# A change to a kernel

A Trainium2 kernel in Tile for eight cores. Each change is traced through the code before it is run; then its result is given, and at the end why.

## The inputs

From the reference program:

~~~python
D_MODEL = 1024
BATCH = 1
SEQ = 512
DEPTH = 1
HEAD_DIM = 64
ATT_Q_HEADS = 8
ATT_KV_HEADS = 2
ATT_GROUP = ATT_Q_HEADS // ATT_KV_HEADS
WINDOW = 128
ROPE_THETA = 10000.0
SGU_HEADS = 8
SGU_CHUNK = 128
ATT_WIDTH = ATT_Q_HEADS * HEAD_DIM
KV_WIDTH = ATT_KV_HEADS * HEAD_DIM
SGU_WIDTH = SGU_HEADS * HEAD_DIM
MIX_WIDTH = ATT_WIDTH + SGU_WIDTH
IN_COLS = ATT_WIDTH + 2 * KV_WIDTH + 2 * SGU_WIDTH
SPLITS = (ATT_WIDTH, ATT_WIDTH + KV_WIDTH, ATT_WIDTH + 2 * KV_WIDTH,
          ATT_WIDTH + 2 * KV_WIDTH + SGU_WIDTH)
PEER_HEADS = 8
PEER_N_KEYS = 128
PEER_N_EXPERTS = PEER_N_KEYS * PEER_N_KEYS
PEER_TOPK = 16
PEER_QDIM = 256
PEER_TOKEN_BLOCK = 128
EPS = 1e-6
kernel_name = "hybrid_sgu_swa_sink_peer_block"
_drawn_inputs = setup_float32
def setup_float32(seed: int = 0) -> dict:
    key = jax.random.key(0)
    ks = jax.random.split(key, 24)
    f32 = jnp.float32
    L, D = DEPTH, D_MODEL
    nrm = lambda k, shape, s: jax.random.normal(k, shape, f32) * s
    gain = lambda k, shape: 1.0 + 0.05 * jax.random.normal(k, shape, f32)
    return {
        "x": jax.random.normal(ks[0], (BATCH, SEQ, D), f32),
        "c": jax.random.normal(ks[1], (BATCH, D), f32),
        "w_ada": nrm(ks[2], (L, D, 6 * D), 0.5 * D ** -0.5),
        "b_ada": nrm(ks[3], (L, 6 * D), 0.02),
        "g_pre_mix": gain(ks[4], (L, D)),
        "g_post_mix": gain(ks[5], (L, D)),
        "g_pre_ffn": gain(ks[6], (L, D)),
        "g_post_ffn": gain(ks[7], (L, D)),
        "w_in": nrm(ks[8], (L, D, IN_COLS), D ** -0.5),
        "w_s": nrm(ks[9], (L, SGU_HEADS, SGU_CHUNK, SGU_CHUNK), SGU_CHUNK ** -0.5),
        "b_s": 1.0 + nrm(ks[10], (L, SGU_HEADS, SGU_CHUNK), 0.02),
        "sgu_ln_g": gain(ks[11], (L, SGU_HEADS, HEAD_DIM)),
        "sgu_ln_b": nrm(ks[12], (L, SGU_HEADS, HEAD_DIM), 0.02),
        "sinks": nrm(ks[13], (L, ATT_Q_HEADS), 0.5),
        "g_att_out": gain(ks[14], (L, ATT_WIDTH)),
        "g_sgu_out": gain(ks[15], (L, SGU_WIDTH)),
        "w_out": nrm(ks[16], (L, MIX_WIDTH, D), MIX_WIDTH ** -0.5),
        "w_query": nrm(ks[17], (L, D, PEER_HEADS * PEER_QDIM), D ** -0.5),
        "sub_keys": nrm(ks[18], (L, PEER_HEADS, 2, PEER_N_KEYS, PEER_QDIM // 2), (PEER_QDIM // 2) ** -0.5),
        "expert_down": nrm(ks[19], (L, PEER_N_EXPERTS, D), D ** -0.5),
        "expert_up": nrm(ks[20], (L, PEER_N_EXPERTS, D), PEER_HEADS ** -0.5),
    }
def setup_float32(seed=0):
    import zlib
    import numpy as np
    out = dict(_drawn_inputs(seed))
    spreads = {}
    factors = {'g_post_ffn': 4.131, 'b_s': 3.058, 'sgu_ln_b': 3.895, 'sinks': 7.413}
    for name, (base, spread) in spreads.items():
        noise = np.random.default_rng([zlib.crc32(name.encode()), seed]).standard_normal(out[name].shape)
        drawn = base * np.exp(spread * noise) if base else spread * noise
        out[name] = __import__('jax').numpy.asarray(drawn.astype(out[name].dtype))
    for name, factor in factors.items():
        out[name] = (out[name] * factor).astype(out[name].dtype)
    return out
def setup_inputs():
    return {k: jnp.asarray(v).astype(jnp.bfloat16) for k, v in setup_float32(0).items()}
~~~

## The kernel

This version passes the check below.

~~~python
import numpy as np
from contextlib import ExitStack
import concourse.bass as bass
from concourse import mybir
from concourse.kernels.custom_comms.mesh import tile_mesh_allgather_device, tile_mesh_alltoall_device
BF = mybir.dt.bfloat16
F32 = mybir.dt.float32
F16 = mybir.dt.float16
U32 = mybir.dt.uint32
ALU = mybir.AluOpType
AF = mybir.ActivationFunctionType
AX = mybir.AxisListType
ET = mybir.EngineType
GRP = [list(range(8))]
EPS = 1e-6
def input_shard_spec():
    e = ("core_a", "core_b", "hbm")
    return {
        "w_ada": (None, e, None),
        "c": (None, e),
        "w_s": (None, e, None, None),
        "b_s": (None, e, None),
        "sgu_ln_g": (None, e, None),
        "sgu_ln_b": (None, e, None),
        "sinks": (None, e),
        "expert_down": (None, e, None),
        "expert_up": (None, e, None),
    }
def _const_f32():
    inv = 10000.0 ** (-np.arange(32, dtype=np.float32) / 32)
    ang = np.arange(512, dtype=np.float32)[:, None] * inv[None, :].astype(np.float32)
    cs = np.stack([np.cos(ang), np.sin(ang)], 1).astype(np.float32)
    return cs.reshape(4, 128, 2, 32).transpose(1, 2, 0, 3).reshape(128, 256)
def _const_bf():
    ident = np.eye(128, dtype=np.float32)
    iota = np.broadcast_to(np.arange(128, dtype=np.float32), (128, 128))
    q = np.arange(128)[:, None]
    k = np.arange(256)[None, :] - 128
    diff = q - k
    valid = (diff >= 0) & (diff < 128)
    m1 = np.where(valid, 0.0, -1e30)
    m0 = np.where(valid & (k >= 0), 0.0, -1e30)
    triu = (np.arange(128)[:, None] <= np.arange(128)[None, :]).astype(np.float32)
    bones = np.zeros((128, 128), np.float32)
    bones[:64, :64] = 1.0 / 512
    bones[64:, 64:] = 1.0 / 512
    ones = np.full((128, 128), 1.0 / 1024, np.float32)
    sel = np.zeros((128, 16), np.float32)
    sel[np.arange(128), np.arange(128) % 16] = 1.0
    return np.concatenate([ident, iota, triu, bones, ones, sel, m0, m1], axis=1)
def kernel(tc, ins, outs):
    with tc.manual_schedule(engines={ET.PE, ET.Activation, ET.DVE, ET.SP}):
        _body(tc, ins, outs)
def _body(tc, ins, outs):
    import ml_dtypes
    nc = tc.nc
    V, S, P, T = nc.vector, nc.scalar, nc.gpsimd, nc.tensor
    SP = nc.sync
    cf_d = nc.inline_tensor(_const_f32(), name="cf_tab")
    cb_d = nc.inline_tensor(_const_bf().astype(ml_dtypes.bfloat16), name="cb_tab")
    e1d = nc.dram_tensor("e1d", [8, 64, 128], F32)
    NM2 = 11
    NW4 = 22
    with ExitStack() as ctx:
        cp = ctx.enter_context(tc.sbuf_pool(name="cp", bufs=1))
        wp = ctx.enter_context(tc.sbuf_pool(name="wp", bufs=1))
        pt = ctx.enter_context(tc.psum_pool(name="pt", bufs=2))
        pb = ctx.enter_context(tc.psum_pool(name="pb", bufs=2))
        mctx = ExitStack()
        pm = mctx.enter_context(tc.psum_pool(name="pm", bufs=1))
        def w4(shape, dt, name):
            return wp.tile(shape, dt, name=name, tag="w4", bufs=NW4)
        def m2(shape, dt, name):
            return wp.tile(shape, dt, name=name, tag="m2", bufs=NM2)
        def m1_(shape, dt, name):
            return wp.tile(shape, dt, name=name, tag="m1", bufs=7)
        def bank(shape, dt=F32, name="bk"):
            return pb.tile(shape, dt, name=name, tag="b")
        def tbank(shape, dt=F32, name="tk"):
            return pt.tile(shape, dt, name=name, tag="t")
        gtile = cp.tile([1, 16], F32, name="gtile")
        gate_n = [0]
        def gate(src):
            j = gate_n[0]
            gate_n[0] += 1
            SP.dma_start(out=gtile[0:1, j:j + 1], in_=src)
        pid = SP.partition_id()
        vpid = V.partition_id()
        NCB = 128 * 5 + 16 + 512
        rows = cp.tile([96, 128], BF, name="rows")
        cb = cp.tile([128, NCB], BF, name="cb")
        cf = cp.tile([128, 256], F32, name="cf")
        wadv = ins["w_ada"][0]
        cpt = cp.tile([128, 1], BF, name="cpt")
        S.dma_start(out=cpt[:], in_=ins["c"][0].unsqueeze(1))
        wada1 = w4([128, 2048], BF, "wada1")
        SP.dma_start(out=wada1[:], in_=wadv[:, 0:2048])
        SP.dma_start(out=cb[:], in_=cb_d[:])
        xv = ins["x"][0].rearrange("(b p) d -> p b d", p=128)
        xt = []
        for b2 in range(2):
            t = w4([128, 2, 1024], BF, f"x{b2}")
            S.dma_start(out=t[:], in_=xv[:, 2 * b2:2 * b2 + 2, :])
            xt += [t[:, 0], t[:, 1]]
        S.dma_start(out=rows[0:48, :], in_=ins["b_ada"][0].rearrange("(r c) -> r c", c=128))
        win = wp.tile([128, 8, 320], BF, name="win")
        wv = ins["w_in"][0].rearrange("(k p) c -> p k c", p=128)
        for j, b in enumerate((0, 512, 640, 768, 1280)):
            off = (pid // 4) * 64 + b if j in (1, 2) else pid * 64 + b
            SP.dma_start(out=win[:, :, j * 64:(j + 1) * 64], in_=wv[:, :, bass.ds(off, 64)])
        for i, nm in enumerate(("g_pre_mix", "g_post_mix", "g_pre_ffn", "g_post_ffn")):
            P.dma_start(out=rows[48 + 8 * i:56 + 8 * i, :], in_=ins[nm][0].rearrange("(r c) -> r c", c=128))
        P.dma_start(out=rows[80:88, 0:64], in_=ins["g_att_out"][0].rearrange("(r c) -> r c", c=64))
        P.dma_start(out=rows[80:88, 64:128], in_=ins["g_sgu_out"][0].rearrange("(r c) -> r c", c=64))
        SP.dma_start(out=cf[:], in_=cf_d[:])
        wsn = cp.tile([128, 128], BF, name="wsn")
        SP.dma_start(out=wsn[:], in_=ins["w_s"][0, 0])
        bs_b = cp.tile([128, 1], BF, name="bs_b")
        SP.dma_start(out=bs_b[:], in_=ins["b_s"][0, 0].unsqueeze(1))
        lng = cp.tile([128, 64], BF, name="lng")
        lnb = cp.tile([128, 64], BF, name="lnb")
        snk_b = cp.tile([128, 1], BF, name="snk_b")
        SP.dma_start(out=lng[:], in_=ins["sgu_ln_g"][0].to_broadcast([128, 64]))
        SP.dma_start(out=lnb[:], in_=ins["sgu_ln_b"][0].to_broadcast([128, 64]))
        SP.dma_start(out=snk_b[:], in_=ins["sinks"][:, :].to_broadcast([128, 1]))
        identb = cb[:, 0:128]
        iota = cb[:, 128:256]
        triu = cb[:, 256:384]
        bones = cb[:, 384:512]
        onesb = cb[:, 512:640]
        sel16 = cb[:, 640:656]
        mask0 = cb[:, 656:912]
        mask1 = cb[:, 912:1168]
        epst = cp.tile([128, 1], F32, name="epst")
        mh = cp.tile([128, 4], F32, name="mh")
        dm = cp.tile([128, 2], F32, name="dm")
        V.memset(epst[:], EPS)
        V.memset(mh[:], -0.5)
        V.memset(dm[:, 0:1], 1.0)
        def preload(func):
            S.activation(dm[:, 1:2], dm[:, 0:1], func)
        ce = cp.tile([128, 1], F32, name="ce")
        ca = cp.tile([128, 1], F32, name="ca")
        cc = cp.tile([128, 2], F16, name="cc")
        preload(AF.Exp)
        S.activation(ce[:], cpt[:], AF.Exp, scale=-1.0)
        preload(AF.Gelu)
        V.tensor_scalar(ce[:], ce[:], 1.0, None, op0=ALU.add)
        V.reciprocal(ce[:], ce[:])
        V.tensor_tensor(out=ca[:], in0=ce[:], in1=cpt[:], op=ALU.mult)
        V.tensor_copy(cc[:, 0:1], ca[:])
        V.tensor_tensor(out=cc[:, 1:2], in0=ca[:], in1=cc[:, 0:1], op=ALU.subtract)
        def ada(w, n, nm):
            pm_ = tbank([128, n, 2], name="pmod" + nm)
            for f in range(n):
                T.matmul(pm_[:, f, :], lhsT=w[f // 16][:, f % 16 * 128:(f % 16 + 1) * 128], rhs=cc[:], start=True, stop=True)
            mine = cp.tile([128, n], F32, name="mymod" + nm)
            V.tensor_reduce(mine[:], pm_[:], axis=AX.X, op=ALU.add)
            allm = cp.tile([128, 8, n], F32, name="modg" + nm)
            tile_mesh_allgather_device(tc, allm[:], mine[:], "R P F -> S P R F", replica_groups=GRP, stream="ada" + nm)
            return allm, mine
        modg1, mine1 = ada([wada1], 16, "1")
        gate(mine1[0:1, 0:1])
        edv = ins["expert_down"][0].rearrange("(i j) d -> j i d", j=128)
        ed_st = {}
        def ld_ed(i2):
            ed_st[i2] = w4([128, 2, 1024], BF, f"ed{i2}")
            for a in range(2):
                SP.dma_start(out=ed_st[i2][:, a, :], in_=edv[:, 2 * i2 + a, :])
        edT = {}
        fillq = list(range(16))
        def fill(n, eng):
            for _ in range(n):
                i = fillq.pop(0)
                if i % 2 == 0:
                    edT[i // 2] = w4([128, 2, 8, 128], BF, f"edT{i // 2}")
                p8 = tbank([128, 8, 128], BF, name=f"pe{i}")
                for k in range(8):
                    T.transpose(p8[:, k, :], ed_st[i // 2][:, i % 2, k * 128:(k + 1) * 128], identb)
                d = edT[i // 2][:, i % 2]
                if eng == "V":
                    V.tensor_copy(d, p8[:])
                else:
                    S.copy(d, p8[:])
        ld_ed(0)
        ld_ed(1)
        wada2 = []
        for q in range(2):
            t = w4([128, 2048], BF, f"wada2{q}")
            SP.dma_start(out=t[:], in_=wadv[:, 2048 + q * 2048:4096 + q * 2048])
            wada2.append(t)
        ld_ed(2)
        ld_ed(3)
        wo = []
        for h2_ in range(4):
            t = w4([128, 2, 1024], BF, f"wo{h2_}")
            for a in range(2):
                SP.dma_start(out=t[a * 64:(a + 1) * 64, :, :],
                             in_=ins["w_out"][0][a * 512 + h2_ * 128:a * 512 + h2_ * 128 + 128, :].rearrange("(h p) d -> p h d", p=64))
            wo.append(t)
        ld_ed(4)
        xT = []
        for half in range(2):
            xT.append(w4([128, 4, 512], BF, f"xT{half}"))
        ss = cp.tile([128, 4], F32, name="ss")
        identf = cp.tile([128, 128], F32, name="identf")
        identh = cp.tile([128, 128], F16, name="identh")
        ii = cp.tile([128, 64], F32, name="ii")
        P.tensor_copy(identh[:], identb)
        P.tensor_copy(identf[:], identb)
        P.tensor_tensor(out=ii[:], in0=identb[:, 0:64], in1=identb[:, 64:128], op=ALU.add)
        junk = m2([128, 1024], BF, "junk")
        for b in range(4):
            S.activation(junk[:], xt[b], AF.Square, accum_out=ss[:, b:b + 1])
            p8 = tbank([128, 8, 128], BF, name=f"px{b}")
            for k in range(8):
                T.transpose(p8[:, k, :], xt[b][:, k * 128:(k + 1) * 128], identb)
            V.tensor_copy(xT[0][:, :, b * 128:(b + 1) * 128], p8[:, 0:4, :])
            V.tensor_copy(xT[1][:, :, b * 128:(b + 1) * 128], p8[:, 4:8, :])
        ps = tbank([128, 88], BF, name="pv")
        T.transpose(ps[:], rows[0:88, :], identb[0:88, 0:88])
        vT = cp.tile([128, 88], F32, name="vT")
        V.tensor_copy(vT[:], ps[:])
        gpm, gqm, gpf, gqf, gout = (vT[:, 48 + 8 * i:56 + 8 * i] for i in range(5))
        msq = cp.tile([128, 4], F32, name="msq")
        r = cp.tile([128, 4], F32, name="r")
        V.tensor_scalar(msq[:], ss[:], 1.0 / 1024, EPS, op0=ALU.mult, op1=ALU.add)
        P.tensor_tensor(out=r[:], in0=msq[:], in1=mh[:], op=ALU.pow)
        ctr = cp.tile([128, 4, 32], F32, name="ctr")
        strr = cp.tile([128, 4, 32], F32, name="strr")
        P.tensor_tensor(out=ctr[:], in0=cf[:, 0:128].rearrange("p (b f) -> p b f", b=4), in1=r[:].unsqueeze(2).to_broadcast([128, 4, 32]), op=ALU.mult)
        P.tensor_tensor(out=strr[:], in0=cf[:, 128:256].rearrange("p (b f) -> p b f", b=4), in1=r[:].unsqueeze(2).to_broadcast([128, 4, 32]), op=ALU.mult)
        mod1 = cp.tile([128, 16], F32, name="mod1")
        V.tensor_reduce(mod1[:], modg1[:].rearrange("p r f -> p f r"), axis=AX.X, op=ALU.add)
        V.tensor_tensor(out=mod1[:], in0=mod1[:], in1=vT[:, 0:16], op=ALU.add)
        sh1, sc1 = mod1[:, 0:8], mod1[:, 8:16]
        a1 = cp.tile([128, 8], F32, name="a1")
        V.scalar_tensor_tensor(a1[:], sc1, 1.0, gpm, op0=ALU.add, op1=ALU.mult)
        wd = wp.tile([128, 8, 320], F16, name="wd")
        shh = cp.tile([128, 8, 2], F16, name="shh")
        for k in range(8):
            if k in (2, 5):
                S.activation(wd[:, k, :], win[:, k, :], AF.Copy, scale=a1[:, k:k + 1])
            else:
                V.tensor_scalar(wd[:, k, :], win[:, k, :], a1[:, k:k + 1], None, op0=ALU.mult)
        V.tensor_copy(shh[:], sh1.unsqueeze(2).to_broadcast([128, 8, 2]))
        rin = cp.tile([128, 4], F32, name="rin")
        rin2 = cp.tile([128, 4, 2], F16, name="rin2")
        V.tensor_tensor(out=rin[:], in0=msq[:], in1=r[:], op=ALU.mult)
        V.tensor_copy(rin2[:, :, 0], rin[:])
        V.tensor_tensor(out=rin2[:, :, 1], in0=rin[:], in1=rin2[:, :, 0], op=ALU.subtract)
        pp = pm.tile([128, 4, 512], F32, name="pp")
        def proj(k):
            for b in range(4):
                T.matmul(pp[:, b, 0:320], lhsT=xT[k // 4][:, k % 4, b * 128:(b + 1) * 128], rhs=wd[:, k, :], start=(k == 0), stop=False)
        for k in range(5):
            proj(k)
        pbias = bank([2, 320], name="pbias")
        for k in range(8):
            T.matmul(pbias[:], lhsT=shh[:, k, :], rhs=win[:, k, :], start=(k == 0), stop=(k == 7))
        prr = bank([2, 4, 128], F16, name="prr")
        for b in range(4):
            T.transpose(prr[:, b, :], rin2[:, b, :], identh[:])
        bias2 = cp.tile([2, 320], F16, name="bias2")
        S.copy(bias2[:], pbias[:])
        rrow = cp.tile([2, 4, 128], F16, name="rrow")
        V.tensor_copy(rrow[:], prr[:])
        for k in range(5, 8):
            proj(k)
        for b in range(4):
            T.matmul(pp[:, b, 0:320], lhsT=rrow[:, b, :], rhs=bias2[:], start=False, stop=True)
        t1 = m2([128, 4, 4, 32], F32, "t1")
        t2 = m2([128, 4, 4, 32], F32, "t2")
        qk16 = m1_([128, 4, 128], F16, "qk16")
        def cw_(t, n):
            return t[:].unsqueeze(2).to_broadcast([128, 4, n, 32])
        pq4 = pp[:, :, 0:128].rearrange("p b (g f) -> p b g f", f=32)
        pqa = pp[:, :, 0:128].rearrange("p b (h a f) -> p b h a f", h=2, a=2)
        t1a = t1[:].rearrange("p b (h a) f -> p b h a f", h=2)
        t2a = t2[:].rearrange("p b (h a) f -> p b h a f", h=2)
        qka = qk16[:].rearrange("p b (h a f) -> p b h a f", h=2, a=2)
        V.tensor_tensor(out=t1[:], in0=pq4, in1=cw_(ctr, 4), op=ALU.mult)
        V.tensor_tensor(out=t2[:], in0=pq4, in1=cw_(strr, 4), op=ALU.mult)
        V.tensor_tensor(out=qka[:, :, :, 0, :], in0=t1a[:, :, :, 0, :], in1=t2a[:, :, :, 1, :], op=ALU.subtract)
        V.tensor_tensor(out=qka[:, :, :, 1, :], in0=t1a[:, :, :, 1, :], in1=t2a[:, :, :, 0, :], op=ALU.add)
        uv = m2([128, 4, 128], F32, "uv")
        v16 = m1_([128, 4, 64], F16, "v16")
        for b in range(4):
            S.activation(uv[:, b, :], pp[:, b, 192:320], AF.Gelu, scale=r[:, b:b + 1])
        for b in range(4):
            S.activation(v16[:, b, :], pp[:, b, 128:192], AF.Copy, scale=r[:, b:b + 1])
        preload(AF.Exp)
        p1 = tbank([128, 128], BF, name="pws")
        T.transpose(p1[:], wsn[:], identb)
        fill(1, "S")
        pqk = bank([64, 2, 4, 128], F16, name="pqk")
        for a in range(2):
            for b in range(4):
                T.transpose(pqk[:, a, b, :], qk16[:, b, a * 64:(a + 1) * 64], identh[:])
        qT = m1_([64, 4, 128], F16, "qT")
        kT = wp.tile([64, 5, 128], F16, name="kT")
        P.memset(kT[:, 0, :], 0.0)
        S.activation(qT[:], pqk[:, 0], AF.Copy, scale=0.125)
        V.tensor_copy(kT[:, 1:5, :], pqk[:, 1])
        mv = cp.tile([128, 4, 2], F32, name="mv")
        bst = cp.tile([128, 4, 6], F32, name="bst")
        for b in range(4):
            V.bn_stats(bst[:, b, :], uv[:, b, 64:128])
        for b in range(4):
            V.bn_aggr(mv[:, b, :], bst[:, b, :])
        snk = cp.tile([128, 1], F32, name="snk")
        V.tensor_copy(snk[:], snk_b[:])
        rs = cp.tile([128, 4], F32, name="rs")
        P.tensor_scalar(rs[:], mv[:, :, 1], EPS, None, op0=ALU.add)
        P.tensor_tensor(out=rs[:], in0=rs[:], in1=mh[:], op=ALU.pow)
        vn = m1_([128, 4, 64], F32, "vn")
        vn16 = m1_([128, 4, 64], F16, "vn16")
        P.tensor_tensor(out=vn[:], in0=uv[:, :, 64:128], in1=mv[:, :, 0:1].to_broadcast([128, 4, 64]), op=ALU.subtract)
        P.tensor_tensor(out=vn[:], in0=vn[:], in1=rs[:].unsqueeze(2).to_broadcast([128, 4, 64]), op=ALU.mult)
        P.tensor_tensor(out=vn[:], in0=vn[:], in1=lng[:].unsqueeze(1).to_broadcast([128, 4, 64]), op=ALU.mult)
        P.tensor_tensor(out=vn16[:], in0=vn[:], in1=lnb[:].unsqueeze(1).to_broadcast([128, 4, 64]), op=ALU.add)
        p16 = m2([128, 4, 256], F16, "p16")
        den = cp.tile([128, 4], F32, name="den")
        negm = cp.tile([128, 4], F32, name="negm")
        mx = cp.tile([128, 4], F32, name="mx")
        psc = []
        for pr in range(2):
            t = bank([128, 2, 256], name=f"psc{pr}")
            psc.append(t)
            for a in range(2):
                b = pr * 2 + a
                T.matmul(t[:, a, :], lhsT=identb, rhs=(mask0 if b == 0 else mask1), start=True, stop=False)
                T.matmul(t[:, a, :], lhsT=qT[:, b, :], rhs=kT[:, b:b + 2, :].rearrange("p a b -> p (a b)"), start=False, stop=True)
        for pr in range(2):
            V.tensor_reduce(mx[:, 2 * pr:2 * pr + 2], psc[pr][:], axis=AX.X, op=ALU.max)
            V.tensor_scalar(negm[:, 2 * pr:2 * pr + 2], mx[:, 2 * pr:2 * pr + 2], snk[:], -1.0, op0=ALU.max, op1=ALU.mult)
            for a in range(2):
                b = pr * 2 + a
                S.activation(p16[:, b, :], psc[pr][:, a, :], AF.Exp, bias=negm[:, b:b + 1], accum_out=den[:, b:b + 1])
        sk_e = cp.tile([128, 4], F32, name="sk_e")
        S.activation(sk_e[:], negm[:], AF.Exp, bias=snk[:])
        bs = cp.tile([128, 1], F32, name="bs")
        V.tensor_copy(bs[:], bs_b[:])
        wsT = cp.tile([128, 128], BF, name="wsT")
        V.tensor_tensor(out=wsT[:], in0=p1[:], in1=triu, op=ALU.mult)
        fill(3, "V")
        rden = cp.tile([128, 4], F32, name="rden")
        ppt = bank([128, 8, 128], F16, name="ppt")
        for b in range(4):
            for a in range(2):
                if b == 0 and a == 0:
                    continue
                T.transpose(ppt[:, 2 * b + a, :], p16[:, b, a * 128:(a + 1) * 128], identh[:])
        pT = m2([128, 8, 128], F16, "pT")
        V.tensor_copy(pT[:, 1:4, :], ppt[:, 1:4, :])
        S.copy(pT[:, 4:8, :], ppt[:, 4:8, :])
        V.tensor_tensor(out=rden[:], in0=den[:], in1=sk_e[:], op=ALU.add)
        V.reciprocal(rden[:], rden[:])
        pmx = tbank([128, 4, 64], name="pmx")
        T.matmul(pmx[:].rearrange("p a b -> p (a b)"), lhsT=wsT[:], rhs=vn16[:].rearrange("p a b -> p (a b)"), start=True, stop=True)
        patt = bank([128, 4, 64], name="patt")
        for b in range(4):
            T.matmul(patt[:, b, :], lhsT=pT[:, 2 * b + 1, :], rhs=v16[:, b, :], start=True, stop=(b == 0))
            if b:
                T.matmul(patt[:, b, :], lhsT=pT[:, 2 * b, :], rhs=v16[:, b - 1, :], start=False, stop=True)
        as_ = m2([128, 4, 128], F32, "as_")
        V.scalar_tensor_tensor(as_[:, :, 64:128], pmx[:], bs[:], uv[:, :, 0:64], op0=ALU.add, op1=ALU.mult)
        V.tensor_tensor(out=as_[:, :, 0:64], in0=patt[:], in1=rden[:].unsqueeze(2).to_broadcast([128, 4, 64]), op=ALU.mult)
        modg2, mine2 = ada(wada2, 32, "2")
        pas = bank([128, 4, 128], name="pas")
        for b in range(4):
            T.transpose(pas[:, b, :], as_[:, b, :], identf[:])
        ysend = m2([128, 8, 64], F32, "ysend")
        S.copy(ysend[:].rearrange("p s (b t) -> p s b t", b=4), pas[:].rearrange("p b (s t) -> p s b t", s=8))
        preload(AF.Sqrt)
        yT = m2([128, 8, 64], F32, "yT")
        tile_mesh_alltoall_device(tc, yT[:], ysend[:], replica_groups=GRP, stream="mix")
        mctx.close()
        pc = ctx.enter_context(tc.psum_pool(name="pc", bufs=4))
        def cbank(shape, dt=F32, name="bk"):
            return pc.tile(shape, dt, name=name, tag="c")
        gate(yT[0:1, 0, 0:1])
        wq = []
        wqv = ins["w_query"][0].rearrange("(k p) c -> p k c", p=128)
        def ld_wq(k):
            t = w4([128, 2048], BF, f"wq{k}")
            for a in range(2):
                SP.dma_start(out=t[:, a * 1024:(a + 1) * 1024], in_=wqv[:, k, a * 1024:(a + 1) * 1024])
            wq.append(t)
        ld_ed(5)
        ld_ed(6)
        ld_ed(7)
        ld_wq(0)
        ld_wq(1)
        sk = w4([128, 16, 128], BF, "sk")
        SP.dma_start(out=sk[:], in_=ins["sub_keys"][0].rearrange("h p n d -> (h p n) d").rearrange("(q r) d -> q r d", r=16))
        def bc(v, w=64):
            return v.unsqueeze(2).to_broadcast([128, 8, w])
        def norm_sq(src, name, w=64):
            sq = wp.tile([128, 8, w], BF, name="sq" + name, tag="sq", bufs=2)
            S.activation(sq[:], src, AF.Square)
            return sq
        def norm_sum(sq, ones_l, name, w=64):
            pss = tbank([128, w], name="pss" + name)
            for k in range(8):
                T.matmul(pss[:], lhsT=ones_l, rhs=sq[:, k, :], start=(k == 0), stop=(k == 7))
            rt = cp.tile([128, w], F32, name="rt" + name)
            S.activation(rt[:], pss[:], AF.Sqrt, bias=epst[:])
            V.reciprocal(rt[:], rt[:])
            return rt[:].unsqueeze(1).to_broadcast([128, 8, w])
        fill(2, "V")
        fill(2, "S")
        mod2 = cp.tile([128, 32], F32, name="mod2")
        V.tensor_reduce(mod2[:], modg2[:].rearrange("p r f -> p f r"), axis=AX.X, op=ALU.add)
        V.tensor_tensor(out=mod2[:], in0=mod2[:], in1=vT[:, 16:48], op=ALU.add)
        gt1, sh2, sc2, gt2 = (mod2[:, 8 * i:8 * i + 8] for i in range(4))
        a2 = cp.tile([128, 8], F32, name="a2")
        V.scalar_tensor_tensor(a2[:], sc2, 1.0, gpf, op0=ALU.add, op1=ALU.mult)
        gg1 = cp.tile([128, 8], F32, name="gg1")
        V.tensor_tensor(out=gg1[:], in0=gt1, in1=gqm, op=ALU.mult)
        gg2 = cp.tile([128, 8], F32, name="gg2")
        V.tensor_tensor(out=gg2[:], in0=gt2, in1=gqf, op=ALU.mult)
        xoT = cp.tile([128, 8, 64], F32, name="xoT")
        for half in range(2):
            V.tensor_copy(xoT[:, half * 4:half * 4 + 4, :].rearrange("p k (b t) -> p k b t", b=4),
                          xT[half][:].rearrange("p k (b q) -> p k b q", b=4)[:, :, :, bass.ds(vpid * 16, 16)])
        sq = norm_sq(yT[:], "y")
        yg = m2([128, 8, 64], F32, "yg")
        V.tensor_tensor(out=yg[:], in0=yT[:], in1=bc(gout), op=ALU.mult)
        rr = norm_sum(sq, bones, "y")
        yh = m1_([128, 8, 64], F16, "yh")
        V.tensor_tensor(out=yh[:], in0=yg[:], in1=rr, op=ALU.mult)
        fill(1, "S")
        pw = cbank([128, 8, 64], name="pw")
        for dc in range(8):
            for h in range(8):
                T.matmul(pw[:, dc, :], lhsT=wo[h // 2][:, h % 2, dc * 128:(dc + 1) * 128], rhs=yh[:, h, :], start=(h == 0), stop=(h == 7))
        sq = norm_sq(pw[:], "w")
        y1 = m2([128, 8, 64], F32, "y1")
        V.tensor_tensor(out=y1[:], in0=pw[:], in1=bc(gg1[:]), op=ALU.mult)
        rr = norm_sum(sq, onesb, "w")
        fill(1, "S")
        V.tensor_tensor(out=y1[:], in0=y1[:], in1=rr, op=ALU.mult)
        x1 = m2([128, 8, 64], F32, "x1")
        V.tensor_tensor(out=x1[:], in0=y1[:], in1=xoT[:], op=ALU.add)
        sq = norm_sq(x1[:], "x")
        h2 = m2([128, 8, 64], F32, "h2")
        V.tensor_tensor(out=h2[:], in0=x1[:], in1=bc(a2[:]), op=ALU.mult)
        rr = norm_sum(sq, onesb, "x")
        V.tensor_tensor(out=h2[:], in0=h2[:], in1=rr, op=ALU.mult)
        h2h = m1_([128, 8, 64], F16, "h2h")
        h2l = m1_([128, 8, 64], F16, "h2l")
        V.tensor_tensor(out=h2h[:], in0=h2[:], in1=bc(sh2), op=ALU.add)
        h2a = wp.tile([128, 8, 512], F16, name="h2a")
        tile_mesh_allgather_device(tc, h2a[:], h2h[:].rearrange("p a b -> p (a b)"), "R P F -> S P R F", replica_groups=GRP, stream="h2")
        V.tensor_tensor(out=h2[:], in0=h2[:], in1=bc(sh2), op=ALU.add)
        V.tensor_tensor(out=h2l[:], in0=h2[:], in1=h2h[:], op=ALU.subtract)
        preload(AF.Gelu)
        for k in range(2, 8):
            ld_wq(k)
        fill(len(fillq), "S")
        skT = wp.tile([128, 16, 128], BF, name="skT")
        for g in range(2):
            p8 = tbank([128, 8, 128], BF, name=f"psk{g}")
            for k in range(8):
                T.transpose(p8[:, k, :], sk[:, g * 8 + k, :], identb)
            S.copy(skT[:].rearrange("p h (a r) -> p r (h a)", r=16)[:, g * 8:(g + 1) * 8, :], p8[:])
        pq = [bank([128, 8, 64], name=f"pq{g}") for g in range(2)]
        def qk_(k):
            for part in (h2h, h2l):
                for hp in range(16):
                    T.matmul(pq[hp // 8][:, hp % 8, :], lhsT=wq[k][:, hp * 128:(hp + 1) * 128], rhs=part[:, k, :],
                             start=(k == 0 and part is h2h and hp % 8 == 0), stop=(k == 7 and part is h2l and hp % 8 == 7))
        AT = wp.tile([128, 16, 512], BF, name="AT")
        def expA(i):
            pa = cbank([128, 512], name=f"pa{i}")
            for k in range(8):
                T.matmul(pa[:].rearrange("p (r t) -> p r t", r=8), lhsT=edT[i // 2][:, i % 2, k, :], rhs=h2a[:, :, k * 64:(k + 1) * 64], start=(k == 0), stop=(k == 7))
            S.activation(AT[:, i, :], pa[:], AF.Gelu)
        for k in range(5):
            qk_(k)
        expA(0)
        expA(1)
        for k in range(5, 8):
            qk_(k)
        qh = m2([128, 16, 64], F16, "qh")
        ql = m2([128, 16, 64], F16, "ql")
        sS = wp.tile([128, 4, 2, 128], F32, name="sS")
        for g in range(2):
            V.tensor_copy(qh[:, g * 8:(g + 1) * 8, :], pq[g][:])
            V.tensor_tensor(out=ql[:, g * 8:(g + 1) * 8, :], in0=pq[g][:], in1=qh[:, g * 8:(g + 1) * 8, :], op=ALU.subtract)
        expA(2)
        for g in range(2):
            pS = tbank([128, 2, 2, 128], name=f"pS{g}")
            for tl in range(2):
                for hh in range(2):
                    h = 2 * (2 * g + tl) + hh
                    for p in range(2):
                        T.matmul(pS[hh * 64:(hh + 1) * 64, tl, p, :], lhsT=qh[:, 2 * h + p, :], rhs=skT[:, 2 * h + p, :], start=True, stop=False)
                        T.matmul(pS[hh * 64:(hh + 1) * 64, tl, p, :], lhsT=ql[:, 2 * h + p, :], rhs=skT[:, 2 * h + p, :], start=False, stop=True)
            V.tensor_copy(sS[:, 2 * g:2 * g + 2], pS[:])
        eu = []
        euv = ins["expert_up"][0].rearrange("(i j) d -> j i d", j=128)
        def ld_eu(i2):
            t = w4([128, 2, 1024], BF, f"eu{i2}")
            SP.dma_start(out=t[:], in_=euv[:, 2 * i2:2 * i2 + 2, :])
            eu.append(t)
        m0 = cp.tile([128, 4, 16], F32, name="m0")
        m1 = cp.tile([128, 4, 16], F32, name="m1")
        ix = cp.tile([128, 4, 16], U32, name="ix")
        nm1 = cp.tile([128, 4], F32, name="nm1")
        s2 = m2([128, 4, 128], F32, "s2")
        e1s = m2([128, 4, 128], F32, "e1s")
        for tl in range(4):
            V.max(m1[:, tl, 0:8], sS[:, tl, 1, :])
        V.tensor_scalar(nm1[:], m1[:, :, 0], -1.0, None, op0=ALU.mult)
        for tl in range(4):
            S.activation(e1s[:, tl, :], sS[:, tl, 1, :], AF.Exp, bias=nm1[:, tl:tl + 1])
        ld_eu(0)
        ld_eu(1)
        for hh in range(2):
            SP.dma_start(out=e1d[hh * 4:hh * 4 + 4].rearrange("l t n -> t l n"), in_=e1s[hh * 64:hh * 64 + 64])
        ld_eu(2)
        ld_eu(3)
        e1b = {}
        def ld_e1b(c):
            e1b[c] = wp.tile([128, 16, 128], F32, name=f"e1b{c}", tag="e1b", bufs=2)
            SP.dma_start(out=e1b[c][:], in_=e1d[:, c * 16:c * 16 + 16, :].rearrange("a t n -> a (t n)").unsqueeze(1).to_broadcast([8, 16, 2048]))
        ld_e1b(0)
        ld_eu(4)
        ld_e1b(1)
        for i2 in range(5, 8):
            ld_eu(i2)
        for tl in range(4):
            V.match_replace(s2[:, tl, :], m1[:, tl, 0:8], sS[:, tl, 1, :], -1e30)
            V.max(m1[:, tl, 8:16], s2[:, tl, :])
        for i in range(3, 8):
            expA(i)
        for tl in range(4):
            V.max(m0[:, tl, 0:8], sS[:, tl, 0, :])
        for tl in range(4):
            V.match_replace(s2[:, tl, :], m0[:, tl, 0:8], sS[:, tl, 0, :], -1e30)
        for tl in range(4):
            V.max(m0[:, tl, 8:16], s2[:, tl, :])
        for tl in range(4):
            V.max_index(ix[:, tl, 0:8], m0[:, tl, 0:8], sS[:, tl, 0, :])
        for tl in range(4):
            V.max_index(ix[:, tl, 8:16], m0[:, tl, 8:16], s2[:, tl, :])
        m0s = cp.tile([128, 4, 16], F32, name="m0s")
        m1s = cp.tile([128, 4, 16], F32, name="m1s")
        V.tensor_tensor(out=m0s[:], in0=m0[:], in1=m0[:, :, 0:1].to_broadcast([128, 4, 16]), op=ALU.subtract)
        V.tensor_tensor(out=m1s[:], in0=m1[:], in1=m1[:, :, 0:1].to_broadcast([128, 4, 16]), op=ALU.subtract)
        cand = cp.tile([128, 4, 54], F32, name="cand")
        off = 0
        for a, b, n in ((0, 1, 16), (1, 2, 8), (2, 4, 5), (4, 8, 3), (8, 16, 1)):
            sz = (b - a) * n
            V.tensor_tensor(out=cand[:, :, off:off + sz].rearrange("p t (a n) -> p t a n", n=n),
                            in0=m0s[:, :, a:b].unsqueeze(3).to_broadcast([128, 4, b - a, n]),
                            in1=m1s[:, :, 0:n].unsqueeze(2).to_broadcast([128, 4, b - a, n]), op=ALU.add)
            off += sz
        ctop = cp.tile([128, 4, 24], F32, name="ctop")
        cw = cp.tile([128, 4, 54], F32, name="cw")
        for tl in range(4):
            V.max(ctop[:, tl, 0:8], cand[:, tl, :])
        for tl in range(4):
            V.match_replace(cw[:, tl, :], ctop[:, tl, 0:8], cand[:, tl, :], -1e30)
        for tl in range(4):
            V.max(ctop[:, tl, 8:16], cw[:, tl, :])
        for tl in range(4):
            V.match_replace(cw[:, tl, :], ctop[:, tl, 8:16], cw[:, tl, :], -1e30)
        for tl in range(4):
            V.max(ctop[:, tl, 16:24], cw[:, tl, :])
        q3 = cp.tile([128, 3, 4, 16], F32, name="q3")
        pre = cp.tile([128, 3, 4, 16], F32, name="pre")
        mid = cp.tile([128, 4], F32, name="mid")
        V.tensor_tensor(out=mid[:], in0=ctop[:, :, 15], in1=ctop[:, :, 16], op=ALU.add)
        V.tensor_copy(pre[:, 1], ctop[:, :, 0:16])
        V.scalar_tensor_tensor(pre[:, 0], mid[:].unsqueeze(2).to_broadcast([128, 4, 16]), 0.5, m0s[:], op0=ALU.mult, op1=ALU.subtract)
        V.tensor_copy(pre[:, 2], m0s[:])
        V.scalar_tensor_tensor(pre[:, 0], m1s[:, :, 15:16].to_broadcast([128, 4, 16]), 1.0 + 1e-5, pre[:, 0], op0=ALU.mult, op1=ALU.max)
        V.tensor_copy(q3[:, 2], ix[:])
        ex = cp.tile([128, 3, 4, 16], F32, name="ex")
        S.activation(ex[:], pre[:], AF.Exp)
        preload(AF.Gelu)
        zz = cp.tile([128, 4], F32, name="zz")
        V.tensor_reduce(zz[:], ex[:, 1], axis=AX.X, op=ALU.add)
        V.tensor_copy(q3[:, 0], ex[:, 0])
        V.reciprocal(zz[:], zz[:])
        V.tensor_tensor(out=q3[:, 1], in0=ex[:, 2], in1=zz[:].unsqueeze(2).to_broadcast([128, 4, 16]), op=ALU.mult)
        for i in range(8, 10):
            expA(i)
        ptk = tbank([128, 3, 64], name="ptk")
        for a in range(3):
            for hh in range(2):
                q = slice(hh * 64, hh * 64 + 64)
                T.matmul(ptk[q, a, :], lhsT=q3[q, a].rearrange("p t k -> p (t k)"), rhs=ii[q, :], start=True, stop=True)
        tk = cp.tile([128, 3, 64], F32, name="tkT")
        V.tensor_copy(tk[:], ptk[:])
        Rt, oht, grt = {}, {}, {}
        def gate_ops(c):
            Rt[c] = w4([128, 16, 128], BF, f"R{c}")
            oht[c] = w4([128, 16, 128], BF, f"oh{c}")
            for t in range(16):
                tt = c * 16 + t
                V.scalar_tensor_tensor(Rt[c][:, t, :], e1b[c][:, t, :], tk[:, 0, tt:tt + 1], e1b[c][:, t, :], op0=ALU.is_ge, op1=ALU.mult)
                (P if t % 4 == 3 else V).tensor_scalar(oht[c][:, t, :], iota, tk[:, 2, tt:tt + 1], tk[:, 1, tt:tt + 1], op0=ALU.is_equal, op1=ALU.mult)
        def gate_mm(c):
            gs = w4([128, 8, 16, 16], BF, f"gs{c}")
            for q4 in range(4):
                pg = bank([128, 4, 128], name=f"pg{c}{q4}")
                for t in range(4):
                    T.matmul(pg[:, t, :], lhsT=Rt[c][:, q4 * 4 + t, :], rhs=oht[c][:, q4 * 4 + t, :], start=True, stop=True)
                S.copy(gs[:].rearrange("p s i t -> p (s i) t")[:, :, q4 * 4:q4 * 4 + 4], pg[:].rearrange("p t i -> p i t"))
            grt[c] = w4([128, 8, 16, 16], BF, f"gr{c}")
            tile_mesh_alltoall_device(tc, grt[c][:].rearrange("p s i t -> p s (i t)"), gs[:].rearrange("p s i t -> p s (i t)"), replica_groups=GRP, stream=f"g{c % 2}")
        gat, yrt, y2t, obt, rrt, sqt, pzt, oat = {}, {}, {}, {}, {}, {}, {}, {}
        def ga_op(c):
            gat[c] = w4([128, 16, 8, 16], BF, f"ga{c}")
            V.tensor_tensor(out=gat[c][:], in0=grt[c][:].rearrange("p r i t -> p i r t"),
                            in1=AT[:].rearrange("p i (r t) -> p i r t", r=8)[:, :, :, c * 16:(c + 1) * 16], op=ALU.mult)
        def experts(c, hooks):
            py = [cbank([128, 512], name=f"py{c}{hf}") for hf in range(2)]
            for i in range(16):
                for hf in range(2):
                    T.matmul(py[hf][:], lhsT=gat[c][:, i].rearrange("p r t -> p (r t)"), rhs=eu[i // 2][:, i % 2, hf * 512:(hf + 1) * 512],
                             start=(i == 0), stop=(i == 15))
                if i in hooks:
                    hooks[i]()
            yb = m2([128, 1024], BF, f"yb{c}")
            S.copy(yb[:, 0:512], py[0][:])
            V.tensor_copy(yb[:, 512:1024], py[1][:])
            yrt[c] = m2([128, 1024], BF, f"yr{c}")
            tile_mesh_alltoall_device(tc, yrt[c][:], yb[:], "R (S t) d -> S (R t) d", replica_groups=GRP, stream=f"y{c % 2}")
        def fin1(c):
            pz = tbank([128, 8, 16], name=f"pz{c}")
            pzt[c] = pz
            for dc in range(8):
                T.matmul(pz[:, dc, :], lhsT=yrt[c][:, dc * 128:(dc + 1) * 128], rhs=sel16, start=True, stop=True)
            sqt[c] = norm_sq(pz[:], f"f{c}", 16)
            y2t[c] = wp.tile([128, 8, 16], F32, name=f"y2{c}", tag="y2", bufs=2)
            V.tensor_tensor(out=y2t[c][:], in0=pz[:], in1=bc(gg2[:], 16), op=ALU.mult)
        def fin2(c):
            rr = norm_sum(sqt[c], onesb, f"f{c}", 16)
            V.tensor_tensor(out=y2t[c][:], in0=y2t[c][:], in1=rr, op=ALU.mult)
            ob = wp.tile([128, 8, 16], BF, name=f"ob{c}", tag="ob", bufs=2)
            V.tensor_tensor(out=ob[:], in0=y2t[c][:], in1=x1[:, :, c * 16:(c + 1) * 16], op=ALU.add)
            oat[c] = m2([128, 8, 8, 16], BF, f"oa{c}")
            tile_mesh_allgather_device(tc, oat[c][:], ob[:], "R P K T -> S P K R T", replica_groups=GRP, stream=f"o{c % 2}")
        def fin3(c):
            osb = m2([128, 1024], BF, f"osb{c}")
            po = tbank([128, 8, 128], BF, name=f"po{c}")
            for k in range(8):
                T.transpose(po[:, k, :], oat[c][:, k].rearrange("p r t -> p (r t)"), identb)
            V.tensor_copy(osb[:], po[:].rearrange("p a b -> p (a b)"))
            SP.dma_start(out=outs[0][0, c * 128:(c + 1) * 128, :], in_=osb[:])
        gate_ops(0)
        for i in range(10, 15):
            expA(i)
        gate_mm(0)
        gate_ops(1)
        ld_e1b(2)
        expA(15)
        preload(AF.Sqrt)
        gate_mm(1)
        ga_op(0)
        experts(0, {})
        ld_e1b(3)
        gate_ops(2)
        gate_mm(2)
        ga_op(1)
        gate_ops(3)
        experts(1, {6: lambda: fin1(0), 10: lambda: fin2(0)})
        gate_mm(3)
        ga_op(2)
        experts(2, {2: lambda: fin3(0), 6: lambda: fin1(1), 10: lambda: fin2(1)})
        ga_op(3)
        experts(3, {2: lambda: fin3(1), 6: lambda: fin1(2), 10: lambda: fin2(2)})
        fin3(2)
        fin1(3)
        fin2(3)
        fin3(3)
~~~

## The check

Each version is built for the chip and then run in the instruction-level simulator with its race detector on. The run must end, and the outputs must be finite and agree with the reference within bounds. A version can fail by a data race, a semaphore race, a deadlock, NaN or inf, wrong values, a read of memory that it has not written, or a refusal by the build. The simulator fills memory that was never written with NaN and refuses most reads of bytes that still belong to an earlier tile. Tile gives a tile its slot at its first write; tiles of one tag take their slots in the order in which the code first writes them, while other ready work may be reordered; a deadlock over slots is found when the kernel is built.

## Change 1, to the kernel above

~~~diff
--- before.py
+++ after.py
@@ -59,8 +59,8 @@
     cf_d = nc.inline_tensor(_const_f32(), name="cf_tab")
     cb_d = nc.inline_tensor(_const_bf().astype(ml_dtypes.bfloat16), name="cb_tab")
     e1d = nc.dram_tensor("e1d", [8, 64, 128], F32)
-    NM2 = 11
-    NW4 = 22
+    NM2 = 10
+    NW4 = 24
     with ExitStack() as ctx:
         cp = ctx.enter_context(tc.sbuf_pool(name="cp", bufs=1))
         wp = ctx.enter_context(tc.sbuf_pool(name="wp", bufs=1))
@@ -92,10 +92,10 @@
         cf = cp.tile([128, 256], F32, name="cf")
         wadv = ins["w_ada"][0]
         cpt = cp.tile([128, 1], BF, name="cpt")
+        wada1 = w4([128, 2048], BF, "wada1")
+        S.dma_start(out=wada1[:], in_=wadv[:, 0:2048])
         S.dma_start(out=cpt[:], in_=ins["c"][0].unsqueeze(1))
-        wada1 = w4([128, 2048], BF, "wada1")
-        SP.dma_start(out=wada1[:], in_=wadv[:, 0:2048])
-        SP.dma_start(out=cb[:], in_=cb_d[:])
+        S.dma_start(out=cb[:, 0:656], in_=cb_d[:, 0:656])
         xv = ins["x"][0].rearrange("(b p) d -> p b d", p=128)
         xt = []
         for b2 in range(2):
@@ -113,6 +113,7 @@
         P.dma_start(out=rows[80:88, 0:64], in_=ins["g_att_out"][0].rearrange("(r c) -> r c", c=64))
         P.dma_start(out=rows[80:88, 64:128], in_=ins["g_sgu_out"][0].rearrange("(r c) -> r c", c=64))
         SP.dma_start(out=cf[:], in_=cf_d[:])
+        SP.dma_start(out=cb[:, 656:1168], in_=cb_d[:, 656:1168])
         wsn = cp.tile([128, 128], BF, name="wsn")
         SP.dma_start(out=wsn[:], in_=ins["w_s"][0, 0])
         bs_b = cp.tile([128, 1], BF, name="bs_b")
@@ -139,6 +140,12 @@
         V.memset(dm[:, 0:1], 1.0)
         def preload(func):
             S.activation(dm[:, 1:2], dm[:, 0:1], func)
+        wz = cp.tile([128, 512], BF, name="wz")
+        V.memset(wz[:], 0.0)
+        def warm(n):
+            t = bank([128, 512], name="warm")
+            for _ in range(n):
+                T.matmul(t[:], lhsT=wz[:, 0:128], rhs=wz[:], start=True, stop=True)
         ce = cp.tile([128, 1], F32, name="ce")
         ca = cp.tile([128, 1], F32, name="ca")
         cc = cp.tile([128, 2], F16, name="cc")
@@ -159,7 +166,9 @@
             allm = cp.tile([128, 8, n], F32, name="modg" + nm)
             tile_mesh_allgather_device(tc, allm[:], mine[:], "R P F -> S P R F", replica_groups=GRP, stream="ada" + nm)
             return allm, mine
+        warm(4)
         modg1, mine1 = ada([wada1], 16, "1")
+        warm(3)
         gate(mine1[0:1, 0:1])
         edv = ins["expert_down"][0].rearrange("(i j) d -> j i d", j=128)
         ed_st = {}
@@ -199,6 +208,8 @@
                              in_=ins["w_out"][0][a * 512 + h2_ * 128:a * 512 + h2_ * 128 + 128, :].rearrange("(h p) d -> p h d", p=64))
             wo.append(t)
         ld_ed(4)
+        ld_ed(5)
+        ld_ed(6)
         xT = []
         for half in range(2):
             xT.append(w4([128, 4, 512], BF, f"xT{half}"))
@@ -253,6 +264,7 @@
         def proj(k):
             for b in range(4):
                 T.matmul(pp[:, b, 0:320], lhsT=xT[k // 4][:, k % 4, b * 128:(b + 1) * 128], rhs=wd[:, k, :], start=(k == 0), stop=False)
+        warm(2)
         for k in range(5):
             proj(k)
         pbias = bank([2, 320], name="pbias")
@@ -287,21 +299,21 @@
         v16 = m1_([128, 4, 64], F16, "v16")
         for b in range(4):
             S.activation(uv[:, b, :], pp[:, b, 192:320], AF.Gelu, scale=r[:, b:b + 1])
-        for b in range(4):
-            S.activation(v16[:, b, :], pp[:, b, 128:192], AF.Copy, scale=r[:, b:b + 1])
-        preload(AF.Exp)
         p1 = tbank([128, 128], BF, name="pws")
         T.transpose(p1[:], wsn[:], identb)
-        fill(1, "S")
-        pqk = bank([64, 2, 4, 128], F16, name="pqk")
+        modg2, mine2 = ada(wada2, 32, "2")
+        pqk = [bank([64, 4, 128], F16, name=f"pqk{a}") for a in range(2)]
         for a in range(2):
             for b in range(4):
-                T.transpose(pqk[:, a, b, :], qk16[:, b, a * 64:(a + 1) * 64], identh[:])
+                T.transpose(pqk[a][:, b, :], qk16[:, b, a * 64:(a + 1) * 64], identh[:])
         qT = m1_([64, 4, 128], F16, "qT")
         kT = wp.tile([64, 5, 128], F16, name="kT")
         P.memset(kT[:, 0, :], 0.0)
-        S.activation(qT[:], pqk[:, 0], AF.Copy, scale=0.125)
-        V.tensor_copy(kT[:, 1:5, :], pqk[:, 1])
+        S.activation(qT[:], pqk[0][:], AF.Copy, scale=0.125)
+        V.tensor_copy(kT[:, 1:5, :], pqk[1][:])
+        for b in range(4):
+            S.activation(v16[:, b, :], pp[:, b, 128:192], AF.Copy, scale=r[:, b:b + 1])
+        preload(AF.Exp)
         mv = cp.tile([128, 4, 2], F32, name="mv")
         bst = cp.tile([128, 4, 6], F32, name="bst")
         for b in range(4):
@@ -345,15 +357,15 @@
         V.tensor_tensor(out=wsT[:], in0=p1[:], in1=triu, op=ALU.mult)
         fill(3, "V")
         rden = cp.tile([128, 4], F32, name="rden")
-        ppt = bank([128, 8, 128], F16, name="ppt")
+        ppt = [bank([128, 4, 128], F16, name=f"ppt{a}") for a in range(2)]
         for b in range(4):
             for a in range(2):
                 if b == 0 and a == 0:
                     continue
-                T.transpose(ppt[:, 2 * b + a, :], p16[:, b, a * 128:(a + 1) * 128], identh[:])
+                T.transpose(ppt[b // 2][:, b % 2 * 2 + a, :], p16[:, b, a * 128:(a + 1) * 128], identh[:])
         pT = m2([128, 8, 128], F16, "pT")
-        V.tensor_copy(pT[:, 1:4, :], ppt[:, 1:4, :])
-        S.copy(pT[:, 4:8, :], ppt[:, 4:8, :])
+        V.tensor_copy(pT[:, 1:4, :], ppt[0][:, 1:4, :])
+        S.copy(pT[:, 4:8, :], ppt[1][:])
         V.tensor_tensor(out=rden[:], in0=den[:], in1=sk_e[:], op=ALU.add)
         V.reciprocal(rden[:], rden[:])
         pmx = tbank([128, 4, 64], name="pmx")
@@ -366,7 +378,6 @@
         as_ = m2([128, 4, 128], F32, "as_")
         V.scalar_tensor_tensor(as_[:, :, 64:128], pmx[:], bs[:], uv[:, :, 0:64], op0=ALU.add, op1=ALU.mult)
         V.tensor_tensor(out=as_[:, :, 0:64], in0=patt[:], in1=rden[:].unsqueeze(2).to_broadcast([128, 4, 64]), op=ALU.mult)
-        modg2, mine2 = ada(wada2, 32, "2")
         pas = bank([128, 4, 128], name="pas")
         for b in range(4):
             T.transpose(pas[:, b, :], as_[:, b, :], identf[:])
@@ -379,7 +390,7 @@
         pc = ctx.enter_context(tc.psum_pool(name="pc", bufs=4))
         def cbank(shape, dt=F32, name="bk"):
             return pc.tile(shape, dt, name=name, tag="c")
-        gate(yT[0:1, 0, 0:1])
+        gate(ysend[0:1, 0, 0:1])
         wq = []
         wqv = ins["w_query"][0].rearrange("(k p) c -> p k c", p=128)
         def ld_wq(k):
@@ -387,13 +398,9 @@
             for a in range(2):
                 SP.dma_start(out=t[:, a * 1024:(a + 1) * 1024], in_=wqv[:, k, a * 1024:(a + 1) * 1024])
             wq.append(t)
-        ld_ed(5)
-        ld_ed(6)
         ld_ed(7)
-        ld_wq(0)
-        ld_wq(1)
-        sk = w4([128, 16, 128], BF, "sk")
-        SP.dma_start(out=sk[:], in_=ins["sub_keys"][0].rearrange("h p n d -> (h p n) d").rearrange("(q r) d -> q r d", r=16))
+        for k in range(6):
+            ld_wq(k)
         def bc(v, w=64):
             return v.unsqueeze(2).to_broadcast([128, 8, w])
         def norm_sq(src, name, w=64):
@@ -408,8 +415,7 @@
             S.activation(rt[:], pss[:], AF.Sqrt, bias=epst[:])
             V.reciprocal(rt[:], rt[:])
             return rt[:].unsqueeze(1).to_broadcast([128, 8, w])
-        fill(2, "V")
-        fill(2, "S")
+        fill(3, "V")
         mod2 = cp.tile([128, 32], F32, name="mod2")
         V.tensor_reduce(mod2[:], modg2[:].rearrange("p r f -> p f r"), axis=AX.X, op=ALU.add)
         V.tensor_tensor(out=mod2[:], in0=mod2[:], in1=vT[:, 16:48], op=ALU.add)
@@ -430,7 +436,7 @@
         rr = norm_sum(sq, bones, "y")
         yh = m1_([128, 8, 64], F16, "yh")
         V.tensor_tensor(out=yh[:], in0=yg[:], in1=rr, op=ALU.mult)
-        fill(1, "S")
+        fill(2, "S")
         pw = cbank([128, 8, 64], name="pw")
         for dc in range(8):
             for h in range(8):
@@ -439,7 +445,7 @@
         y1 = m2([128, 8, 64], F32, "y1")
         V.tensor_tensor(out=y1[:], in0=pw[:], in1=bc(gg1[:]), op=ALU.mult)
         rr = norm_sum(sq, onesb, "w")
-        fill(1, "S")
+        fill(3, "S")
         V.tensor_tensor(out=y1[:], in0=y1[:], in1=rr, op=ALU.mult)
         x1 = m2([128, 8, 64], F32, "x1")
         V.tensor_tensor(out=x1[:], in0=y1[:], in1=xoT[:], op=ALU.add)
@@ -447,6 +453,7 @@
         h2 = m2([128, 8, 64], F32, "h2")
         V.tensor_tensor(out=h2[:], in0=x1[:], in1=bc(a2[:]), op=ALU.mult)
         rr = norm_sum(sq, onesb, "x")
+        fill(2, "S")
         V.tensor_tensor(out=h2[:], in0=h2[:], in1=rr, op=ALU.mult)
         h2h = m1_([128, 8, 64], F16, "h2h")
         h2l = m1_([128, 8, 64], F16, "h2l")
@@ -456,15 +463,11 @@
         V.tensor_tensor(out=h2[:], in0=h2[:], in1=bc(sh2), op=ALU.add)
         V.tensor_tensor(out=h2l[:], in0=h2[:], in1=h2h[:], op=ALU.subtract)
         preload(AF.Gelu)
-        for k in range(2, 8):
+        gate(h2h[0:1, 0, 0:2].bitcast(F32))
+        for k in range(6, 8):
             ld_wq(k)
-        fill(len(fillq), "S")
-        skT = wp.tile([128, 16, 128], BF, name="skT")
-        for g in range(2):
-            p8 = tbank([128, 8, 128], BF, name=f"psk{g}")
-            for k in range(8):
-                T.transpose(p8[:, k, :], sk[:, g * 8 + k, :], identb)
-            S.copy(skT[:].rearrange("p h (a r) -> p r (h a)", r=16)[:, g * 8:(g + 1) * 8, :], p8[:])
+        sk = w4([128, 16, 128], BF, "sk")
+        SP.dma_start(out=sk[:], in_=ins["sub_keys"][0].rearrange("h p n d -> (h p n) d").rearrange("(q r) d -> q r d", r=16))
         pq = [bank([128, 8, 64], name=f"pq{g}") for g in range(2)]
         def qk_(k):
             for part in (h2h, h2l):
@@ -477,12 +480,18 @@
             for k in range(8):
                 T.matmul(pa[:].rearrange("p (r t) -> p r t", r=8), lhsT=edT[i // 2][:, i % 2, k, :], rhs=h2a[:, :, k * 64:(k + 1) * 64], start=(k == 0), stop=(k == 7))
             S.activation(AT[:, i, :], pa[:], AF.Gelu)
-        for k in range(5):
+        for k in range(6):
             qk_(k)
         expA(0)
-        expA(1)
-        for k in range(5, 8):
+        for k in range(6, 8):
             qk_(k)
+        fill(len(fillq), "V")
+        skT = wp.tile([128, 16, 128], BF, name="skT")
+        for g in range(2):
+            p8 = tbank([128, 8, 128], BF, name=f"psk{g}")
+            for k in range(8):
+                T.transpose(p8[:, k, :], sk[:, g * 8 + k, :], identb)
+            S.copy(skT[:].rearrange("p h (a r) -> p r (h a)", r=16)[:, g * 8:(g + 1) * 8, :], p8[:])
         qh = m2([128, 16, 64], F16, "qh")
         ql = m2([128, 16, 64], F16, "ql")
         sS = wp.tile([128, 4, 2, 128], F32, name="sS")
@@ -663,9 +672,9 @@
         preload(AF.Sqrt)
         gate_mm(1)
         ga_op(0)
-        experts(0, {})
         ld_e1b(3)
         gate_ops(2)
+        experts(0, {})
         gate_mm(2)
         ga_op(1)
         gate_ops(3)
~~~

### Trace

1. The diff, hunk by hunk.
 - `NM2` goes 11 to 10 and `NW4` 22 to 24: slots of tags `m2` and `w4`.
 - `wada1` moves to the ACT queue; `cb` is loaded in two pieces, columns 0:656 on ACT and 656:1168 on SP.
 - New tile `wz` and helper `warm(n)`: matmuls into a tag `b` bank; calls `warm(4)`, `warm(3)`, `warm(2)`.
 - `ld_ed(5)`, `ld_ed(6)` move before `xT`.
 - `ada(wada2, 32, "2")` moves up to just after `p1`; `v16` and the Exp preload move below `qT`/`kT`; one `fill(1, "S")` goes.
 - `pqk` and `ppt` each become two tag `b` tiles.
 - The `yT` gate becomes a gate on `ysend`; `wq` 0..5 load there; `sk` moves after `wq` 6, 7, behind a new gate on `h2h`.
 - The `fill` counts are redistributed.
 - The `qk_`/`expA` sequence is rewritten; the `skT` block moves after it.
 - `ld_e1b(3)` and `gate_ops(2)` move before `experts(0, {})`.

2. Space. A `w4` tile is 4096 B per partition, so 24 take 98304. An `m2` tile is 2048 B, so 10 take 20480. `m1` takes 7 × 1024 = 7168. The rest of `wp`: win 5120, wd 5120, kT 1280, sq 2048, h2a 8192, skT 4096, AT 16384, sS 4096, e1b 16384, y2 1024, ob 512, together 64256. `wp` is 190208. `cp`, with 32 B padding and the new `wz` of 1024, comes to 22080. The total is 212288. The Trainium skill's SBUF page gives about 208 KiB usable, 212992 B. It fits by a few hundred B, counting only tiles printed here; what the collective helpers allocate is not printed.

3. PSUM. `pt` 2, `pb` 2 and `pm` 4 banks make 8; after `mctx.close()` `pc` takes the four. `warm` uses `pb`, so no bank is added. Each `warm` tile is [128, 512] F32, exactly 2 KiB, and each matmul starts and stops its own group. `wz` is written by `V.memset(wz[:], 0.0)` first. Nothing reads the warm bank, so no wait on a reader holds it.

4. Tag `b` order: warm, warm, warm, pbias, prr, pqk0, pqk1, psc0, psc1, ppt0, ppt1, patt, pas. Can PE wait on a copy behind it? pqk0 and pqk1 need pbias and prr released by `S.copy(bias2...)` and `V.tensor_copy(rrow...)`, both earlier. psc0 and psc1 need the qT and kT copies, earlier. ppt0 and ppt1 need the exps on psc0 and psc1, issued before. patt and pas need the pT copies, issued before. No cycle.
 Indexing: b=3, a=1 writes `ppt[1][:, 3, :]`, read as `pT[:, 7]`. b=0, a=1 writes `ppt[0][:, 1, :]`, inside the read `1:4`. Slot 0 is unwritten and unread.

5. Tag `t`: p1, pmod2, then pe0. pmod2 is released by the reduce in `ada`, p1 by `wsT`, which precedes `fill(3, "V")` in DVE order. Closed. `wada2` is loaded by SP after the first gate and before the `wo` loads; the moved `ada` does not depend on anything later.

6. Fill counts: 3 + 3 + 2 + 3 + 2 leave 3 for `fill(len(fillq), "V")`, so i = 0..15 all run. Half 0 of each pair creates its `edT`. `ed7`, needed at i=14, loads after the `ysend` gate. Closed.

7. Tag `w4` with 24 slots. In code order: wada1 1, x 2-3, ed0-1 4-5, wada2 6-7, ed2-3 8-9, wo 10-13, ed4-6 14-16, xT 17-18, edT0-1 19-20, ed7 21, wq0-5 22-27. The 25th to 27th need three releases: wada1 and both x tiles are finished by then. edT2 is 28th, with wada2 and ed0 also free. edT3..edT6 are 29..32, with ed1..ed4 freed by the fills. wq6, wq7 and sk are 33..35, edT7 36; by then `wo` and `xT` are dead once `pw` and `xoT` are done. At most 19 are live around edT7: ed6, ed7, eight wq, eight edT, sk. Eight eu and eight edT with R0, oh0, gs0, gr0, R1, oh1 make 22. No deadlock is visible.

8. Tag `m2` with 10: junk, t1, t2, uv, p16, pT, as_, ysend, yT, yg fill ten. y1 and later take junk, t1, t2, p16, all finished. Only x1 stays to the end; late live tiles are x1 with a few of yb, yr, oa, osb. Closed.

9. The gates. `h2h[0:1, 0, 0:2].bitcast(F32)` is two F16 seen as one F32, matching the 4-byte destination: no cast on SP. Its producer `h2h` is written by DVE before it. `ysend` is written by `S.copy` before its gate. `gtile` uses 3 of 16 columns. Closed.

10. The split `cb`: identb, triu and sel16 end at 656; mask0 begins at 656. Both pieces have a writer before the mask matmuls. Closed.

11. The expert sequence. Which i does `expA` get? The new lines are `for k in range(6): qk_(k)`, `expA(0)`, `for k in range(6, 8): qk_(k)`. The line `-        expA(1)` is removed. Is it put back elsewhere? Added lines contain no `expA`. The later hunk's header moves 663 to 672, the same offset of 9 that this hunk ends with, so nothing is added between. The remaining calls are `expA(2)`, `range(3, 8)`, `range(8, 10)`, `range(10, 15)` and `expA(15)`. The set is 0, 2, 3, ..., 15: i = 1 is missing.

12. Who else writes `AT[:, 1, :]`? The sole writer of `AT` is `S.activation(AT[:, i, :], pa[:], AF.Gelu)` with that i. `AT` has its own tag in `wp`, which stays open, and no memset. So 512 bf16 per partition, bytes 1024..2047 of the tile, are never written.
 Who reads them? `ga_op(0)` takes `AT[:].rearrange("p i (r t) -> p i r t", r=8)[:, :, :, 0:16]` with the i dim whole, so `gat[0][:, 1]` comes from unwritten bytes. The simulator fills these with NaN, and `experts(0)` at i=1 would carry NaN into both `py` halves. It holds on every schedule.

13. Remaining move: `ld_e1b(3)` reuses e1b1, finished with `gate_ops(1)`; e1b2 reused e1b0 after `gate_ops(0)`. `gate_ops(2)` adds R2 and oh2 beside eight eu, gr1 and ga0: 12 of 24. `gate_mm(2)` still follows `experts(0, {})`, so the `g0` stream order is unchanged. Closed.

14. Weighing. Space is tight but fits, and slots and banks close. The one certain fault is the lost `expA(1)`: `ga_op(0)` reads a slice of `AT` that no instruction writes. That read is met before any output exists; NaN downstream is its consequence. The forecast is a failure by reading memory that was never written, with NaN as the other name for the same fault.

Verdict before the run: it reads memory that it has not written, or goes out of bounds (chance of passing: 3 in 100).

### Result

The version read memory that it had not written, or went out of bounds.

~~~text
concourse.bass_interp.WorkerFailure: Worker process crashed during simulation: 1 (exit code 1), 2 (exit code 1), 3 (exit code 1), 4 (exit code 1), 5 (exit code 1), 6 (exit code 1), 7 (exit code 1), 8 (exit code 1)
Worker 1 raised RuntimeError: Attempt to read data for sbuf tensor AT_885 (id: 125) accessed memory that's partially uninitialized
(The other workers' errors are in this exception's `raised`, and on stderr.)
~~~

## Trying a fix

Steps 11 and 12 already found this fault. The message's `AT_885`, "partially uninitialized", is the tile `AT`, whose slice `AT[:, 1, :]` lost its writer, `expA(1)`. The repair has to restore that one call; beside `expA(0)` its other half of `edT[0]` is ready.

~~~diff
--- before.py
+++ after.py
@@ -484,4 +484,5 @@
             qk_(k)
         expA(0)
+        expA(1)
         for k in range(6, 8):
             qk_(k)
~~~

All 16 slices of `AT` now have a writer before `ga_op(0)`. The call needs `edT[0]`, filled by the first `fill(3, "V")`, and `h2a`, which `expA(0)` needs too. It adds no SBUF and takes one of the four tag `c` banks; `pw` is finished. The build already accepted the slots. What the first fault may have hidden is a race or wrong values in the moved gates and collectives; the trace shows neither, so a pass is likely. Chance of passing: 90 in 100.

The patched version passed the check.

The run confirms that the added `expA(1)` cures the fault and that the build and race detector accept the change's other moves together; no hunk was tested alone, and the patched version was not run on a chip. No part of the change is given up; `qk_(6)` and `qk_(7)` now follow one more group of matmuls on PE. Any later point before `ga_op(0)` would also give the slice its writer before it is read.

## Why change 1 failed

The deciding rule is the checker's: a VectorE read of SBUF bytes that were never written is refused. In the first kernel the call beside `expA(0)` protected these lines.

A chip would be harmed (not run): it would multiply the gate by whatever bytes lay in that slice, and `experts` would add the product with the i = 1 rows of `eu[0]` to every token's sum.

The trace in hindsight. Step 11 decided it, by listing the remaining calls and using the hunk offsets to rule out an unseen replacement; step 12, which also holds, found the sole writer and the reader. The NaN that step 12 expects in `py` was not reached: the read itself was refused. The first run already settled that the tight space and the slot order build, since the simulator ran. The pass of the patched version, which keeps all the moves, adds that the gates, the fills and the moved collectives end without a race and with right values. Step 2 left open what the collective helpers allocate; the build shows that it fits.

To carry over. When a change regroups unrolled calls that each fill one slice of a tile, list the indices still called over the whole kernel and compare them with the slices that the reader takes, since a dropped call that was a slice's only writer leaves that slice unwritten.
